# A change to a kernel

A Trainium2 kernel in raw Bass. Each change is traced through the code before it is run; then its result is given, and at the end why.

## The inputs

From the reference program:

~~~python
D_MODEL = 1024
BATCH = 1
SEQ = 256
DEPTH = 1
GRID_W = 64
CTX_LEN = 256
HEAD_DIM = 64
GLA_WIDTH = D_MODEL // 4
RWKV_WIDTH = D_MODEL // 4
SSD_WIDTH = D_MODEL - GLA_WIDTH - RWKV_WIDTH
GLA_HEADS = GLA_WIDTH // HEAD_DIM
GLA_DV = HEAD_DIM
GLA_DK = HEAD_DIM // 2
GLA_KEY_WIDTH = GLA_HEADS * GLA_DK
GLA_GATE_RANK = 16
GLA_GATE_TAU = 16.0
GLA_CHUNK = 16
RWKV_HEADS = RWKV_WIDTH // HEAD_DIM
RWKV_N = HEAD_DIM
RWKV_DECAY_RANK = 32
RWKV_A_RANK = 32
RWKV_GATE_RANK = 64
RWKV_DECAY_SCALE = 0.606531
RWKV_LN_EPS = 64e-5
SSD_HEADS = SSD_WIDTH // HEAD_DIM
SSD_P = HEAD_DIM
SSD_N = 128
SSD_GROUPS = 2
SSD_CONV = 4
SSD_CHUNK = 64
N_EXPERTS = 32
TOP_K = 4
D_FF = D_MODEL
SWIGLU_LIMIT = 7.0
SWIGLU_ALPHA = 1.702
NORM_EPS = 1e-6
GLA_COLS = 2 * GLA_KEY_WIDTH + 2 * GLA_WIDTH + 2 * GLA_GATE_RANK
RWKV_COLS = 3 * RWKV_WIDTH + 2 * RWKV_DECAY_RANK + RWKV_A_RANK + RWKV_GATE_RANK
SSD_XBC = SSD_WIDTH + 2 * SSD_GROUPS * SSD_N
IN_COLS = GLA_COLS + RWKV_COLS + SSD_COLS
~~~

The reference program's inputs, by name, type and shape:

~~~text
x: float32 [1, 256, 1024]
c: float32 [1, 1024]
ctx: float32 [1, 256, 1024]
c_ctx: float32 [1024]
w_ada: float32 [1, 1024, 6144]
b_ada: float32 [1, 6144]
norm1_g: float32 [1, 1024]
norm2_g: float32 [1, 1024]
w_in: float32 [1, 1024, 3280]
gla_gate_w: float32 [1, 2, 16, 128]
gla_gate_b: float32 [1, 2, 128]
gla_norm_g: float32 [1, 4, 64]
rw_mu: float32 [1, 2, 928]
rw_w0: float32 [1, 2, 256]
rw_w2: float32 [1, 2, 32, 256]
rw_a0: float32 [1, 256]
rw_a2: float32 [1, 32, 256]
rw_g2: float32 [1, 64, 256]
rw_kk: float32 [1, 256]
rw_ka: float32 [1, 256]
rw_rk: float32 [1, 4, 64]
rw_lnx_g: float32 [1, 4, 64]
rw_lnx_b: float32 [1, 4, 64]
ssd_conv_w: float32 [1, 4, 1024]
ssd_conv_b: float32 [1, 1024]
ssd_dt_bias: float32 [1, 2, 8]
ssd_a_log: float32 [1, 2, 8]
ssd_d: float32 [1, 8]
ssd_norm_g: float32 [1, 512]
w_out: float32 [1, 1024, 1024]
router_w: float32 [1, 1024, 32]
router_b: float32 [1, 32]
moe_w_gu: float32 [1, 32, 1024, 2048]
moe_b_gu: float32 [1, 32, 2048]
moe_w_down: float32 [1, 32, 1024, 1024]
moe_b_down: float32 [1, 32, 1024]
final_norm_g: float32 [1024]
~~~

## The kernel

This version passes the check below. Parts that the changes do not touch are left out, as marked.

~~~python
from contextlib import ExitStack
import concourse.bass as bass
import numpy as np
from concourse import mybir
from concourse.alu_op_type import AluOpType as ALU
F32 = mybir.dt.float32
I32 = mybir.dt.int32
ACT = mybir.ActivationFunctionType
P = 128
D, L, NT = 1024, 256, 512
KD = D // P
GRID_W = 64
DECAY = 0.606531
E, TOPK, FF, SLOTS = 32, 4, 1024, 64
# ... lines 15 to 22 stand in the diff
EPS = 1e-6
NC_LEVELS = (64, 32, 16, 8, 4, 2, 1)
GLA0, RW0, SSD0, DT0 = 0, 800, 1728, 3264
(C_ID, C_TI, C_ONE, C_TIB, C_TX, C_TXB, C_BTI, C_BTX, C_BTIB, C_BTXB, C_HEAD) = range(11)
C_LEVEL = 11
C_DIAG2 = C_LEVEL + len(NC_LEVELS)
C_GBLK = C_DIAG2 + 1
C_IOTA = C_GBLK + 2
C_SMALL = C_IOTA + 1
C_N = C_SMALL + 3
(S_LT, S_GT, S_LE, S_GE, S_ID) = range(5)
def constants():
# ... lines 35 to 43 left out
    last = np.zeros((P, P))
    last[:, :64] = np.arange(64)
    last[:, 64] = np.arange(P) % E
    last[:, 65] = (np.arange(P) // E + 1) * SLOTS
    last[:, 66] = last[:, 65]
    last[:, 80:96] = u % 32 == np.arange(16)[None, :]
    last[:, 96:128] = u % 32 == np.arange(32)[None, :]
# ... lines 51 to 54 left out
    return np.ascontiguousarray(np.concatenate([np.broadcast_to(b, (P, P)) for b in blocks] + [wide, last, small], 1),
# ... lines 56 to 58 left out
        self.full, self.free, self.at = full, free, {}
# ... lines 60 to 68 left out
        g, _, before, _ = self.at[name]
# ... lines 70 to 74 left out
        g, value, _, _ = self.at[name]
# ... lines 76 to 79 left out
        g, _, before, _ = self.at[name]
        eng.wait_ge(self.free[g], before + parts)
    def emptied(self, eng, name):
        g, _, _, after = self.at[name]
# ... lines 84 to 106 left out
    return sum(n for _, n in ranges_of(g))
def spots():
    at = {}
# ... lines 110 to 192 left out
def hybrid_block(nc, a):
    with ExitStack() as ctx:
        sem = lambda name: ctx.enter_context(nc.semaphore(name))
        arena = ctx.enter_context(nc.sbuf_tensor("arena", [P, WORDS], F32))
        ints = ctx.enter_context(nc.sbuf_tensor("ints", [P, 2 * EXTRA + 8], I32))
        PS = ctx.enter_context(nc.psum_tensor("PS", [P, 8, 512], F32))
        class Area:
            def __init__(self, start, end):
                self.at, self.end = start, end
            def take(self, *shape):
                n = int(np.prod(shape))
                ap = arena[:, self.at:self.at + n]
                self.at += n
                assert self.at <= self.end, (self.at, self.end, shape)
                if len(shape) == 2:
                    ap = ap.rearrange("p (a b) -> p a b", a=shape[0])
                if len(shape) == 3:
                    ap = ap.rearrange("p (a b c) -> p a b c", a=shape[0], b=shape[1])
                if len(shape) == 4:
                    ap = ap.rearrange("p (a b c d) -> p a b c d", a=shape[0], b=shape[1], c=shape[2])
                return ap
        keep = Area(0, WORDS)
# ... lines 215 to 223 left out
        mats = arena[:, mats_at:keep.at]
        dtw_and_next = arena[:, dtw_at:dtw_at + KD * 16 + 16]
# ... lines 226 to 231 left out
        xT, cat = keep.take(KD, L), keep.take(KD, L)
        slots = [None] * 14
        for s in (2, 3, 4, 5, 0, 1):
            slots[s] = keep.take(2048)
        big0 = keep.at - 4096
        u_area = Area(keep.at, WORDS)
# ... lines 238 to 244 left out
        tail = Area(WORDS - 8192, WORDS)
        xtok, hT = tail.take(4, D), tail.take(KD, NT)
        for s in range(2):
            slots[12 + s] = hT.rearrange("p k t -> p (k t)")[:, 2048 * s:2048 * s + 2048]
        sa = Area(scratch0, WORDS - 8192)
        diagR = sa.take(4, P)
        sb_ = Area(scratch0, WORDS - 4096)
# ... lines 252 to 259 left out
        gs_ = Area(sb_.at, WORDS - 4096)
        Sst = sb_.take(2, 512)
        eD, EI, CI, WD = sb_.take(2, 768), sb_.take(2, 512), sb_.take(2, 512), sb_.take(2, 768)
        xa = Area(xw_at, xw_at + 2048)
        gE, gkt = xa.take(2, 256), xa.take(2, P)
        ssq = arena[:, xw_at:xw_at + 1024].rearrange("p (a b) -> p a b", a=4)
        gkw, gvk = gs_.take(2, 256), gs_.take(4, 256)
        gSt = gs_.take(2, 256)
        gcum, qI = gs_.take(2, L), gs_.take(2, L)
        lv, lk = gs_.take(2, 512), gs_.take(2, 512)
        att = gs_.take(4, 2, L)
        gz = att[:, 0:2].rearrange("p h a b -> p (h a) b")
        gzt = att[:, 2:4].rearrange("p h a b -> p (h a) b")
        dt_quarters = gz.rearrange("p a b -> p (a b)")[:, 0:NT]
        gO, gsq = gs_.take(2, L), gs_.take(2, L)
        RWKV_WORDS = 18464
# ... lines 276 to 283 stand in the diff
        PLAIN, TURNED, SERIES = 0, 1, 2
        bm = [low.take(4, 64) for _ in range(2)]
        rp = Area(big0 - 4096, big0)
        lw = rp.take(4, 512)
        kk, ba = rp.take(2, NT), rp.take(2, NT)
        ktmp = [arena[:, big0 + 1024 * i:big0 + 1024 * i + 1024].rearrange("p (a b) -> p a b", a=2) for i in range(2)]
        level_masks = Area(C_LEVEL * P, C_GBLK * P)
        QG = [level_masks.take(4, 2, 64) for _ in range(2)]
        rhop = [ra.take(2, 2, 2, 64) for _ in range(2)]
        Sh = [ra.take(6, 2, 64) for _ in range(2)]
# ... lines 294 to 302 left out
        AR = [AR[d].rearrange("p (i c) x (q t) -> p i c q x t", i=2, q=2) for d in range(2)]
        be = [ra.take(2, P) for _ in range(2)]
        ka = [ra.take(2, P) for _ in range(2)]
        beh = [ra.take(2, P) for _ in range(2)]
        kah = [ra.take(2, P) for _ in range(2)]
        eb = [ra.take(3, 2, P) for _ in range(2)]
        wc = [ra.take(2, 8) for _ in range(2)]
        Vt = ra.take(4, 256)
        oT, bon, rgt = ra.take(2, L), ra.take(2, L), ra.take(2, L)
        assert ra.at <= WORDS
# ... lines 313 to 322 stand in the diff
        this_e = ma.take(SLOTS)
        gates, spos = ma.take(2, E), ma.take(2, E)
        wide = ma.take(2, E + 4)
        lgt = wide[:, :, 0:E]
        top8 = ma.take(2, 8)
        ibase = ma.take(E + EXTRA)
        cand, onehot = ma.take(4), ma.take(EXTRA)
        xpos = ma.take(4)
        after = lambda first, n: Area(first.offset, first.offset + n)
        masks = Area(C_TXB * P, C_IOTA * P)
# ... lines 333 to 335 left out
        factors = after(W2A, 1024)
        ye, actT = factors.take(512), factors.take(4, 2, SLOTS)
        rows = after(csil, 768)
        SW, sel = rows.take(2, L), rows.take(2, 2 * SLOTS)
        gT = after(rtw, 256).take(L)
        small_masks = after(C[:, C_SMALL, :], 256)
        rt1, rt2 = small_masks.take(2, E), small_masks.take(2, E)
        left = small_masks.take(2, E + 4)
        BD = slice(64, 64 + E)
        r2 = sgm[:, 0:L]
# ... lines 346 to 353 stand in the diff
        R = Rounds(round_table(), full, free)
        bank_full = [sem(f"bank_full{g}") for g in range(8)]
        bank_free = [sem(f"bank_free{g}") for g in range(8)]
        Q = Rounds(rwkv_round_table(), bank_full, bank_free)
        named = lambda names: [sem(n) for n in names.split()]
        ident_in = sem("ident_in")
        consts_in, params_in, x_in, mats_in, xT_in = named("consts_in params_in x_in mats_in xT_in")
# ... lines 361 to 368 stand in the diff
        silu_c, squares1, var1, root_ready, diag_ready, mod_ready = named("silu_c squares1 var1 root_ready diag_ready mod_ready")
        conv_init, conv_silu = named("conv_init conv_silu")
        dt_abs, dt_exp, dt_ready, ctx_w, xw_ready = named("dt_abs dt_exp dt_ready ctx_w xw_ready")
        E_ready, w_ready, ssq_ready, sn_std = named("E_ready w_ready ssq_ready sn_std")
        gz_abs, gz_exp, g_ready, gkw_ready, qi_exp, qi_ready = named("gz_abs gz_exp g_ready gkw_ready qi_exp qi_ready")
        lv_arg, lv_exp, lk_ready, level_half, gsq_ready, gn_std, gla_done = named("lv_arg lv_exp lk_ready level_half gsq_ready gn_std gla_done")
        rw_tanh, rz_sig, lw_ready, kk_sq, rw_pre, gate_sig = named(
            "rw_tanh rz_sig lw_ready kk_sq rw_pre gate_sig")
        rw_in, squares_ready, cat_ready = named("rw_in squares_ready cat_ready")
        hats_ready, diag_set, series_set = named("hats_ready diag_set series_set")
# ... lines 379 to 423 left out
        used, n_ada = [], 8
        for g, names in enumerate(W_GROUPS):
            for name in names:
                for j in range(len(PROJ[name])):
                    if name == names[-1] and j == len(PROJ[name]) - 1:
                        used.append(("in", g))
                    for _ in range(ADA_AFTER.get((name, j), 0)):
                        used.append(("ada", n_ada))
                        n_ada += 1
        loads += [streamed(kind, n) for kind, n in (("in", 0), ("in", 1), ("ada", 8), ("ada", 9))]
        loads += [streamed(kind, n + 2) for kind, n in used if n + 2 < (len(W_GROUPS) if kind == "in" else 24)]
        loads += [(2 + n, 1, "out", n) for n in range(4)]
        base = [0] * 14
        holder = [None] * 14
        place, before = {}, {}
        for s, width, kind, n in loads:
            before[kind, n] = sorted({h for h in holder[s:s + width] if h})
            base[s] += 1
            place[kind, n] = (s, base[s])
            for q in range(s, s + width):
                holder[q] = (s, base[s])
        for n in range(0, 8, 2):
            place["ada", n + 1] = place["ada", n]
        def w_in_tile(n):
            s = place["in", n][0]
            lo = {0: big0, 2: big0 - 8192}[s]
# ... lines 450 to 468 stand in the diff
            def slot_wait(kind, n):
                for s, count in before[kind, n]:
                    sp.wait_ge(slot_free[s], count)
            def load_ada(n):
                s = place["ada", n][0]
                slot_wait("ada", n)
                if n < 8:
                    first = arena[:, slots[s].offset:slots[s].offset + 4096]
                    sp.dma_start(first, a["ada_first"][n // 2].rearrange("p k c -> p (k c)")).then_inc(slot_full[s], 16)
                else:
                    sp.dma_start(slots[s], a["ada_rest"][n - 8]).then_inc(slot_full[s], 16)
            sp.dma_start(prm, a["params"]).then_inc(params_in, 16)
            sp.dma_start(Cb(C_ID), a["consts"][:, 0:P]).then_inc(ident_in, 16)
            for n in (0, 2, 4):
                load_ada(n)
            sp.dma_start(xtok, a["tokens"]).then_inc(x_in, 16)
            load_ada(6)
            sp.dma_start(mats, a["mats"]).then_inc(mats_in, 16)
            sp.dma_start(Cb(1, C_N - 1), a["consts"][:, P:]).then_inc(consts_in, 16)
            for s, _, kind, n in loads[4:]:
                if kind == "in":
                    size = KD * width_of(n)
                    slot_wait("in", n)
                    sp.dma_start(w_in_tile(n).rearrange("p k c -> p (k c)"), a["w_in"][w_in_at[n]:w_in_at[n] + P * size].rearrange("(p x) -> p x", p=P))\
                        .then_inc(slot_full[s], 16)
                elif kind == "ada":
# ... lines 495 to 507 stand in the diff
                sp.dma_start(slots[s], a["w_out"][n]).then_inc(slot_full[s], 16)
            sp.wait_ge(cat_ready, 1)
# ... lines 510 to 531 stand in the diff
            def load_group(m, past=False):
# ... lines 533 to 546 stand in the diff
                with sp.Fori(0, extra) as j:
                    e = sp.value_load(ints[0:1, bass.ds(j + 8, 1)], min_val=0, max_val=E - 1)
                    for s in range(PER):
                        r, used = extra_at(j, s)
                        sp.wait_ge(ring_free[r], used)
                        load_slot(r, e, s)
            for i in range(2):
                sp.wait_ge(out_ready, i + 1)
                sp.dma_start(a["out"][0, i * P:(i + 1) * P, :], result[:, i, :]).then_inc(out_done, 16)
            sp.wait_ge(out_done, 32)
# ... lines 557 to 629 left out
        def _(act):
# ... lines 631 to 636 left out
            def inverse_root(dst, src):
                step(act.activation(dst, src, ACT.Ln))
# ... lines 639 to 835 left out
            inverse_root(bon_tmp, bon_tmp).then_inc(root_ready, 1)
            act.activation(small[:, 44:45], Cb(C_ONE)[:, 0:1], ACT.Ln)
            R.arrived(act, "m5")
            for half in range(2):
                rows = slice(64 * half, 64 * half + 64)
                step(act.copy(m5h[rows, :], pair("m5")[rows, 512 * half:512 * half + 512]))
            R.drained("m5", act.copy(m5r[BD, :], pair("m5")[BD, :]))
            R.emptied(act, "n2")
            inverse_root(r2, r2).then_inc(root_ready, 1)
            for k in range(KD):
# ... lines 846 to 854 stand in the diff
            R.drained("hk0", act.copy(by_parity(h2k[:, 0, :]), in_pairs(pair("hk0"))))
            R.arrived(act, "hk1")
            R.drained("hk1", act.copy(by_parity(h2k[:, 1, :]), in_pairs(pair("hk1"))))
            act.activation(small[:, 44:45], Cb(C_ONE)[:, 0:1], ACT.Sigmoid)
            def copy_gathered(half, count, buffer, bank):
                act.wait_ge(gathered, count)
                act.copy(hg[:, buffer, 4 * half:4 * half + 4, :].rearrange("p k t -> p (k t)"), PS[:, bank, :]).then_inc(hg_ready, 1)
            def sigmoid_half(n, half):
                act.wait_ge(glu_ready, n * 2 + (half + 1))
                act.activation(sgm[:, 256 * half:256 * half + 256], glu[:, 256 * half:256 * half + 256], ACT.Sigmoid, scale=ALPHA).then_inc(sig_ready, 1)
            def copy_actT(n, half, src):
                act.wait_ge(actT_done, n * 2 + (half + 1))
                act.copy(actT[:, 2 * half:2 * half + 2].rearrange("p a b c -> p (a b c)"), src).then_inc(actT_ready, 1)
# ... lines 868 to 870 left out
            def expert(m, i, gathers):
                n = m * GROUP + i
# ... lines 873 to 892 left out
            with act.Fori(0, E // GROUP - 1) as m:
                for i in range(GROUP):
                    expert(m, i, True)
            for i in range(GROUP):
                expert(E // GROUP - 1, i, i < 2)
            R.emptied(act, "lst")
            extra = act.value_load(ints[0:1, 0:1], min_val=0, max_val=EXTRA)
            with act.If(extra > 0):
                with act.Fori(0, extra) as j:
# ... lines 902 to 908 left out
        def level_out(dve, i):
# ... lines 910 to 912 left out
            for x in range(2):
                blocks = att[:, 2 * x:2 * x + 2].rearrange("p h a b -> p h (a b)").rearrange("p h (i t) -> p h i t", t=P)
                src = pair(f"l{i}").rearrange("p (h r) -> p h r", h=2)[:, :, 256 * x:256 * x + 256].rearrange("p h (i t) -> p h i t", t=P)
                if i == 0:
                    ins = dve.tensor_tensor(blocks[:, :, 0:4:3, :], src, Cb(C_DIAG2).unsqueeze(1).unsqueeze(1).to_broadcast([P, 2, 2, P]), ALU.mult)
                elif i == 1:
                    ins = dve.tensor_copy(blocks[:, :, 1:3, :], src)
                else:
                    mask = Cb(C_LEVEL + i - 2).bitcast(I32).unsqueeze(1).unsqueeze(1).to_broadcast([P, 2, 2, P])
                    ins = dve.copy_predicated(blocks[:, :, 0:4:3, :], mask, src)
            R.drained(f"l{i}", ins)
        @block.vector
        def _(dve):
# ... lines 926 to 981 left out
            def add_neighbours(dst, src, n, taps, name, last):
                work = []
                for off, wgt in taps:
                    for d_, s_ in zip(rows_of(dst, n), rows_of(src, n)):
# ... lines 986 to 988 left out
                for i, (d_, s_, wgt) in enumerate(work):
                    ins = dve.scalar_tensor_tensor(out=d_, in0=s_, scalar=wgt, in1=d_, op0=ALU.mult, op1=ALU.add)
                    if last and i == len(work) - 1:
# ... lines 992 to 1002 left out
            def shift(name, c, *dsts):
                R.arrived(dve, name)
                for j, (dst, m, n) in enumerate(dsts):
                    src = pair(name)[0:m, 512 * j:512 * j + n]
                    run(dve.tensor_scalar(dst[0:m, :], src, muc[0:m, c + j:c + j + 1], None, ALU.mult))
                    add_neighbours(dst[0:m, :], src, n, [(-1, B(c + j)[0:m, :]), (1, B(8 + c + j)[0:m, :])], name, j == len(dsts) - 1)
# ... lines 1009 to 1117 left out
            def exponents(h):
                e, dc = eD[:, h % 2, :], pair(f"dc{h // 2}")[:, 512 * (h % 2):512 * (h % 2) + 512]
                R.partly(dve, f"dc{h // 2}", 1 + 2 * (h % 2))
                for i, (lo, hi, src, col) in enumerate(((0, 256, dc[:, 0:256], cumc[:, 2, h:h + 1]),
# ... lines 1122 to 1124 left out
                    ins = dve.tensor_scalar(e[:, lo:hi], src, col, 0.0, ALU.subtract, ALU.min)
# ... lines 1126 to 1128 left out
            def weights(h):
# ... lines 1130 to 1136 left out
                for i, (lo, hi, src, col) in enumerate(((0, 256, sf[:, 0:256], dtk[:, 2, h:h + 1]),
# ... lines 1138 to 1140 left out
                    ins = dve.scalar_tensor_tensor(out=w[:, lo:hi], in0=e[:, lo:hi], scalar=col, in1=src, op0=ALU.mult, op1=ALU.mult)
# ... lines 1142 to 1322 left out
            for i in range(2):
                R.arrived(dve, f"w{i}")
                dve.wait_ge(xT_in, 16)
                for j in range(4):
                    k = 4 * i + j
                    ins = dve.scalar_tensor_tensor(out=xT[:, k, :], in0=pair(f"w{i}")[:, L * j:L * j + L], scalar=mod[:, 16 + k, 0:1],
                                                   in1=xT[:, k, :], op0=ALU.mult, op1=ALU.add)
# ... lines 1330 to 1334 left out
                half = flat(xT[:, 4 * i:4 * i + 4, :])
                dve.tensor_tensor(sq2[:, 4 * L * i:4 * L * i + 4 * L], half, half, ALU.mult).then_inc(squares_ready, 1)
# ... lines 1337 to 1339 left out
            for k in range(KD):
                dve.scalar_tensor_tensor(out=h2T[:, k, :], in0=xT[:, k, :], scalar=A2[:, k:k + 1], in1=r2,
# ... lines 1342 to 1371 left out
            def select_pair(first):
                for i in range(2):
                    for b in range(2):
                        ins = dve.tensor_scalar(sel[:, i, SLOTS * b:SLOTS * b + SLOTS], slot_ids, spos[:, i, bass.ds(first + b, 1)], None, ALU.is_equal)
# ... lines 1376 to 1382 left out
            def weigh_tokens(e, pos):
                for i in range(2):
                    ins = dve.tensor_scalar(selw[:, i, :, :], slot_ids.unsqueeze(1).to_broadcast([P, 2, SLOTS]), pos(i), gates[:, i, bass.ds(e, 1)],
                                            ALU.is_equal, ALU.mult)
                    ins.then_inc(selw_ready, 1)
                dve.tensor_copy(this_e[0:2 * E, :], lastc[0:2 * E, bass.ds(e + 96, 1)].to_broadcast([2 * E, SLOTS])).then_inc(te_ready, 1)
            def pos_of(e):
                return lambda i: spos[:, i, bass.ds(e, 1)]
            def activate(n, up_done):
                up_done()
                for half in range(2):
                    cols = slice(256 * half, 256 * half + 256)
                    at = n * 4 + 2 * half
                    by_rest = lambda ap: ap[:, cols].rearrange("p (k q) -> p q k", k=2)
                    of_half = lambda x: PS[:, x, :].rearrange("p (q k) -> p q k", k=4)[:, :, 2 * half:2 * half + 2]
                    dve.tensor_scalar(by_rest(glu), of_half(0), LIMIT, None, ALU.min).then_inc(glu_ready, 1)
                    dve.tensor_scalar(by_rest(lin), of_half(1), LIMIT, -LIMIT, ALU.min, ALU.max).then_inc(moe_vec, 1)
                    dve.wait_ge(glu_ready, n * 2 + (half + 1))
                    dve.wait_ge(moe_vec, at + 1)
                    dve.scalar_tensor_tensor(out=lin[:, cols], in0=lin[:, cols], scalar=1.0, in1=glu[:, cols], op0=ALU.add, op1=ALU.mult).then_inc(moe_vec, 1)
                    dve.wait_ge(moe_vec, at + 2)
                    dve.wait_ge(sig_ready, n * 2 + (half + 1))
                    dve.tensor_tensor(act_[:, cols], lin[:, cols], sgm[:, cols], ALU.mult).then_inc(act_ready, 1)
# ... lines 1406 to 1412 stand in the diff
                    dve.wait_ge(selT_done, n + 1)
                    weigh_tokens(n + 1, pos_of(n + 1))
                if selects:
                    dve.wait_ge(gathered, n + 3)
# ... lines 1417 to 1423 stand in the diff
                dve.wait_ge(selT_done, j + E)
                for i in range(2):
                    dve.tensor_scalar(xpos[:, i:i + 1], spos[:, i, bass.ds(e, 1)], ibase[:, bass.ds(j + E, 1)], None, ALU.subtract).then_inc(extra_pos, 1)
                dve.wait_ge(extra_pos, j * 2 + 2)
                for i in range(2):
# ... lines 1429 to 1438 stand in the diff
            dve.wait_ge(late_in, 48)
            R.emptied(dve, "m5")
            dve.tensor_tensor(bdn[BD, :], bdn[BD, :], m5r[BD, :], ALU.mult).then_inc(bias_gated, 1)
            dve.wait_ge(gathered, 2)
            select_pair(2)
            def overflow_places():
                R.arrived(dve, "idx")
                R.drained("idx", dve.tensor_copy(cd[:, 1:2], pair("idx", 1)[0:96, :]))
                R.emptied(dve, "idx")
                dve.tensor_scalar(onehot[0:96, :], lastc[0:96, 0:EXTRA], cd[:, 1:2], cd[:, 0:1], ALU.is_equal, ALU.mult).then_inc(onehot_ready, 1)
# ... lines 1449 to 1454 left out
            LAST = E // GROUP - 1
            with dve.Fori(0, AHEAD) as m:
                for i in range(GROUP):
                    expert(m, i, True, i % 2 == 1)
            for i in range(GROUP):
                expert(AHEAD, i, True, i % 2 == 1)
            with dve.Fori(AHEAD + 1, LAST) as m:
                for i in range(GROUP):
                    expert(m, i, True, i % 2 == 1, None, True)
            for i in range(GROUP):
                expert(LAST, i, i < GROUP - 1, False, (None, None, overflow_places, overflow_list)[i], True)
# ... lines 1466 to 1470 left out
            with dve.If(extra > 0):
                with dve.Fori(0, extra) as j:
                    e = dve.value_load(ints[0:1, bass.ds(j + 8, 1)], min_val=0, max_val=E - 1)
# ... lines 1474 to 1483 left out
        def _(pe):
            owed = []
            def mm(out, lhsT, rhs, start=True, stop=True, skip=False):
                ins = pe.matmul(out, lhsT, rhs, start=start, stop=stop, skip_group_check=skip)
                return ins
# ... lines 1489 to 1498 left out
            def modulation(n):
# ... lines 1500 to 1504 left out
                for j in range(4):
                    at = slots[s].offset + 512 * j + (2048 * (n % 2) if n < 8 else 0)
                    ins = mm(pair(f"ada{i}")[32 * j:32 * j + 32, 0:512], csil[:, n % 8, :], arena[:, at:at + 512],
                             start=n % 8 == 0, stop=n % 8 == 7, skip=True)
                    if j < 3:
                        pay(ins)
                if n % 8 < 7:
                    if n >= 8 or n % 2:
                        ins.then_inc(slot_free[s], 1)
                else:
                    R.filled(f"ada{i}", ins)
                    owed.append(slot_free[s])
# ... lines 1517 to 1546 left out
            for k in range(KD):
                j = k % 4
                w = dtw_and_next[:, 16 * k:16 * k + 32]
                ins = mm(pair("dtp")[32 * j:32 * j + 32, 0:512], w, hT[:, k, :], start=k < 4, stop=k >= 4, skip=True)
# ... lines 1551 to 1558 left out
            def project_in(name, j, ks=range(KD)):
# ... lines 1560 to 1573 left out
                if j == tiles - 1:
                    R.filled(name, ins)
                    if name == names[-1]:
                        owed.append(slot_free[s])
# ... lines 1578 to 1581 left out
            def level(i, part):
# ... lines 1583 to 1589 left out
                src = KQ if i == 0 else lk[:, (i - 1) % 2, :].rearrange("p (x t) -> p x t", x=2)
                for s in range(2):
                    t = 1 - s if i == 1 else s
                    for hh in range(2):
                        rows = slice(32 * (2 * part + hh), 32 * (2 * part + hh) + 32)
                        at = 512 * hh + 256 * part + s * P
                        ins = mm(pair(name)[:, at:at + P], src[rows, 0, s * P:s * P + P], src[rows, 1, t * P:t * P + P])
# ... lines 1597 to 1600 left out
            def values_by_token(name):
                R.claim(pe, name)
                src = gvT if name == "gvt" else vT
                for t in range(4):
                    for c in range(2):
                        ins = pe.transpose(pair(name)[:, 256 * t + c * P:256 * t + c * P + P], src[:, c, t * P:t * P + P], ident)
# ... lines 1607 to 1715 left out
            for q in range(2):
                for p in range(2):
                    h = 2 * q + p
                    for t in range(2):
                        mm(pair("go")[64 * p:64 * p + 64, 256 * q:256 * q + 256], gvk[:, 2 + t, 64 * h:64 * h + 64], att[:, h, t, :],
                           start=t == 0, stop=False, skip=True)
                for d in range(2):
                    ins = mm(pair("go")[:, 256 * q:256 * q + 256], gSt[:, d, P * q:P * q + P], qI[:, d, :], start=False, stop=d == 1, skip=True)
# ... lines 1724 to 1744 left out
            def head_pair(q):
                R.claim(pe, f"yp{q}")
                for hh in range(2):
# ... lines 1748 to 1752 left out
                    mm(out[:, 0:256], x2_, w[:, 0:256], stop=False, skip=True)
                    mm(out[:, 128:256], x3_, w[:, 256:384], start=False, stop=False, skip=True)
                    mm(out[:, 0:128], x2_, w[:, 384:512], start=False, stop=False, skip=True)
                    mm(out[:, 0:256], x3_, w[:, 512:768], start=False, stop=False, skip=True)
                    mm(out[:, 0:256], Sst[:, 0, 64 * h:64 * h + 64], ci[:, 0:256], start=False, stop=False, skip=True)
                    ins = mm(out[:, 0:256], Sst[:, 1, 64 * h:64 * h + 64], ci[:, 256:512], start=False, skip=True)
# ... lines 1759 to 1844 left out
            def tokens(s):
                for d in range(2):
# ... lines 1847 to 1849 left out
                    for x, src in enumerate((beh[d], kah[d])):
                        for c in range(2):
                            ins = pe.transpose(bank(name)[:, 256 * x + c * P:256 * x + c * P + P], src[:, c, :], ident)
# ... lines 1853 to 1870 left out
            def double(s, j, d):
# ... lines 1872 to 1881 left out
                for r, u in tiles:
                    mm(out(r, u)[:, :, SERIES, :], ident[halves(r), halves(r)], XT[d][halves(r), s % 2, u, :, SERIES, :], stop=False, skip=True)
                for m in range(2):
                    if j < DOUBLINGS - 1:
                        for r, u in tiles:
                            x = XT[d][halves(r), s % 2, u, m]
                            mm(out(r, u)[:, m, PLAIN, :], x[:, TURNED, :], x[:, PLAIN, :], start=False, stop=False, skip=True)
                    first = TURNED if j < DOUBLINGS - 2 else SERIES
                    for r, u in tiles:
                        x = XT[d][halves(r), s % 2, u, m]
                        ins = mm(out(r, u)[:, m, first:SERIES + 1, :], x[:, PLAIN, :], x[:, first:SERIES + 1, :], start=False, stop=m == 1, skip=True)
# ... lines 1893 to 1919 left out
            def updates(s):
                for d in range(2):
# ... lines 1922 to 1924 left out
                    for c in range(2):
                        for x in range(2):
                            for p in range(2):
                                for q in range(2):
                                    h = 2 * c + p
                                    mv = QG[d][halves(q), o_of(h), 0, :] if x else Vt[halves(q), tt, 64 * h:64 * h + 64]
                                    ins = mm(out[halves(p), q, 64 * c:64 * c + 64], bt_of(s, d, 1 - x, q, h), mv, start=x == 0, stop=x == 1, skip=True)
# ... lines 1932 to 1942 left out
            def outputs(s):
                for d in range(2):
# ... lines 1945 to 1947 left out
                    for c in range(2):
# ... lines 1949 to 1952 left out
                        for x in range(2):
                            for p in range(2):
                                for q in range(2):
                                    h = 2 * c + p
                                    st = QG[d][halves(q), o_of(h), 0, :] if x else Vt[halves(q), tt, 64 * h:64 * h + 64]
                                    ins = mm(out[halves(p), q, P + 64 * c:P + 64 * c + 64], st, (mb if x else mk)[d][halves(q), s - 2, o_of(h), :],
                                             start=x == 0, stop=x == 1, skip=True)
# ... lines 1960 to 2014 left out
            for tt in (2, 3):
                for q in range(2):
                    for c in range(2):
                        at = L * c + P * (tt - 2) + 64 * q
                        for d in range(2):
                            s = TILE_ORDER[d].index(tt)
                            i = 2 * s + (q if d == 0 else 1 - q)
                            for p in range(2):
                                ins = mm(bank("ro")[halves(p), at:at + 64], state(d, i)[halves(p), c, :], rhop[d][halves(p), s - 2, q, c, :],
                                         start=d == 0, stop=d == 1, skip=True)
            Q.filled("ro", ins)
            def project(i, tiles_k):
                for k in tiles_k:
# ... lines 2028 to 2030 left out
                    w = slots[s].rearrange("p (k c) -> p k c", k=2)[:, k % 2, :]
                    for j in range(4):
                        m = 4 * i + j
                        ins = mm(pair(f"w{i}")[:, L * j:L * j + L], w[:, m * P:m * P + P], cat[:, k, :],
                                 start=k == 4 and j % 2 == 0, stop=k == 3, skip=True)
# ... lines 2036 to 2051 left out
            owed.extend(slot_free[2 + n] for n in range(4))
# ... lines 2053 to 2068 left out
            def residual(t):
                R.claim(pe, f"xk{t}")
                for k in range(KD):
                    ins = mm(pair(f"xk{t}")[:, k * P:k * P + P], xT[:, k, t * P:t * P + P], ident, start=k % 4 == 0, stop=False, skip=True)
                R.filled(f"xk{t}", ins)
            def by_token(t):
                R.claim(pe, f"hk{t}")
                for k in range(KD):
                    ins = pe.transpose(pair(f"hk{t}")[:, k * P:k * P + P], h2T[:, k, t * P:t * P + P], ident)
# ... lines 2078 to 2081 left out
            for k in range(KD):
                pe.wait_ge(h2_ready, k + 1)
                j = k % 4
                ins = mm(pair("rt")[32 * j:32 * j + 32, 0:L], rtw[:, k, :], h2T[:, k, :], start=k < 4, stop=k >= 4, skip=True)
# ... lines 2086 to 2100 left out
            def scatter(buffer, ts, last=False):
                for t in ts:
                    for half in range(2):
                        rows = slice(64 * half, 64 * half + 64)
                        ins = mm(PS[:, 4 + 2 * t + half, :], SW[rows, buffer, t * P:t * P + P], ye[rows, :], start=False, stop=last, skip=True)
                return ins
            def weighted_bias(t):
                pe.wait_ge(bias_gated, 1)
                for half in range(2):
                    mm(PS[:, 4 + 2 * t + half, :], gT[BD, t * P:t * P + P], bdn[BD, 512 * half:512 * half + 512], start=False, stop=False, skip=True)
            def keep_warm(n):
                for _ in range(n):
                    mm(PS[:, 2, 0:P], ident, ident)
            def gather(half, bank):
                for k in range(4):
# ... lines 2116 to 2135 stand in the diff
                    if k == 3:
# ... lines 2137 to 2144 stand in the diff
                    ins = pe.transpose(PS[:, 3, t * P:t * P + P], selw[:, t, :, :].rearrange("p a b -> p (a b)"), ident)
                ins.then_inc(selT_done, 1)
            def turn(n, half, dst):
                pe.wait_ge(act_ready, n * 2 + (half + 1))
                if half == 0:
                    pe.wait_ge(sw_ready, n + 2)
# ... lines 2151 to 2168 stand in the diff
                n = m * GROUP + i
                at = lambda s: ring_at(m, i, s, past)
                first = isinstance(m, int) and n == 0
                def scatter_before():
                    if not first:
                        pe.wait_ge(ye_ready, n + 1)
                        pe.wait_ge(sw_ready, n + 1)
                        scatter((i + 1) % 2, (0,))
                    select_back(n)
                if i % 2 == 0:
                    pe.wait_ge(hg_ready, n + (1 if first else 2))
                up(n, at, lambda k: hg[:, i // 2, k, SLOTS * (i % 2):SLOTS * (i % 2) + SLOTS], scatter_before, first)
                if opening:
                    opening()
                if not first:
                    scatter((i + 1) % 2, (1,))
                turn(n, 0, PS[:, 3, 0:256])
                if closing:
                    closing()
                if gathers:
                    if i % 2 == 0:
                        pe.wait_ge(sel_ready, n * 2 + 8)
# ... lines 2191 to 2197 stand in the diff
                n = j + E
                at = lambda s: extra_at(j, s)
                pe.wait_ge(ye_ready, n + 1)
                pe.wait_ge(sw_ready, n + 1)
                scatter(1, (0, 1))
                select_back(n)
                pe.wait_ge(sel_ready, j * 2 + (2 * E + 2))
                for k in range(KD):
                    for t in range(2):
                        ins = mm(PS[:, 2, SLOTS * k:SLOTS * k + SLOTS], h2k[:, t, k * P:k * P + P], sel[:, t, 0:SLOTS], start=t == 0, stop=t == 1)
# ... lines 2208 to 2213 left out
                down(n, at)
            def gates_by_expert():
# ... lines 2216 to 2219 left out
                pe.wait_ge(late_in, 48)
                pe.wait_ge(gates_ready, 1)
                for t in range(2):
                    ins = mm(bank_of("gt")[BD, t * P:t * P + P], gates[:, t, :], ident, skip=True)
# ... lines 2224 to 2241 left out
            LAST = E // GROUP - 1
# ... lines 2243 to 2246 left out
            with pe.Fori(1, AHEAD) as m:
                for i in range(GROUP):
                    expert(m, i, True)
            for i in range(GROUP):
                expert(AHEAD, i, True)
            with pe.Fori(AHEAD + 1, LAST) as m:
                for i in range(GROUP):
                    expert(m, i, True, past=True)
            for i in range(GROUP):
# ... lines 2256 to 2258 left out
            with pe.If(extra > 0):
                pe.wait_ge(fg_ready, 2)
                with pe.Fori(0, extra) as j:
# ... lines 2262 to 2264 left out
            for t in range(2):
                scatter(1, (t,), last=True).then_inc(scattered, 1)
_KEPT = ["moe_w_gu", "moe_b_gu", "moe_w_down", "moe_b_down"]
def lay_out(inputs):
# ... lines 2269 to 2294 left out
    xT = one["x"].T.reshape(KD, P, L).transpose(1, 0, 2)
    ada = by_rows(w_ada)
    laid = dict(consts=constants(), params=params, mats=mats, tokens=tokens, xT=xT,
# ... lines 2298 to 2317 left out
~~~

## The check

Each version is built for the chip and then run in the instruction-level simulator with its race detector on. The run must end, and the outputs must be finite and agree with the reference within bounds. A version can fail by a data race, a semaphore race, a deadlock, NaN or inf, wrong values, a read of memory that it has not written, or a refusal by the build. The simulator fills memory that was never written with NaN and refuses most reads of bytes that still belong to an earlier tile.

## Change 1, to the kernel above

~~~diff
--- before.py
+++ after.py
@@ -15,8 +15,8 @@
 LOWEST = -3.0e38
 EXTRA = L * TOPK // SLOTS
 WORDS = 53152
-RING = 8
-PER = 6
+RING = 4
+PER = 3
 GROUP = 4
 AHEAD = 5
 LIMIT, ALPHA = 7.0, 1.702
@@ -276,8 +276,6 @@
         ra = Area(WORDS - RWKV_WORDS, WORDS)
         early_at = WORDS - RWKV_WORDS - 2 * 4096
         assert early_at >= after_rwkv_inputs
-        first_blocks = Area(early_at, WORDS - RWKV_WORDS)
-        first_blocks = [first_blocks.take(4096) for _ in range(2)]
         low = Area(big0, big0 + 4096)
         XT = [low.take(2, 4, 192) for _ in range(2)]
         XT = [XT[d].rearrange("p i (u m) (x t) -> p i u m x t", u=2, x=3) for d in range(2)]
@@ -313,10 +311,10 @@
         osq = Z[0].rearrange("p i o x k -> p (i o x k)")[:, 0:512]
         bon_tmp = eb[0].rearrange("p a b c -> p (a b c)")[:, 0:512]
         ma, mb_ = Area(big0 + 4096, early_at), Area(WORDS - RWKV_WORDS, WORDS)
+        h2T_at = mb_.at
         h2T = mb_.take(KD, L)
-        mb_.take(2048)
-        after_cat = mb_.take(4096)
-        held = [mb_.take(4096) for _ in range(2)]
+        mb_.take(6144)
+        held = mb_.take(8192)
         hg = mb_.take(2, KD, 2 * SLOTS)
         h2k, bgrow = ma.take(2, D), ma.take(FF)
         bdn, m5r, fgr = bgrow, hg[:, 1].rearrange("p k t -> p (k t)"), hg[:, 0].rearrange("p k t -> p (k t)")
@@ -346,8 +344,8 @@
         partial = glu[:, 0:L]
         msk3 = act_[:, 0:192].rearrange("p (a b) -> p a b", a=2)
         sq2 = h2k.rearrange("p a b -> p (a b)")
-        ring_start = first_blocks + [slots[0], after_cat, slots[2], slots[4]] + [xT.rearrange("p k t -> p (k t)"), h2T.rearrange("p k t -> p (k t)")]
-        ring = [arena[:, ap.offset:ap.offset + 4096] for ap in ring_start] + held
+        ring_start = (early_at, slots[4].offset, xT.offset, h2T_at, held.offset)
+        ring = [arena[:, at:at + 8192] for at in ring_start]
         result = ring[0][:, 0:2 * D].rearrange("p (a b) -> p a b", a=2)
         full = [sem(f"pair_full{g}") for g in range(5)]
         free = [sem(f"pair_free{g}") for g in range(5)]
@@ -361,8 +359,8 @@
         late_in = sem("late_in")
         zeroed = sem("zeroed")
         slot_full = {s: sem(f"slot_full{s}") for s in (0, 1, 2, 3, 4, 5, 12, 13)}
-        ring_full = [sem(f"ring_full{r}") for r in range(RING + 2)]
-        ring_free = [sem(f"ring_free{r}") for r in range(RING + 2)]
+        ring_full = [sem(f"ring_full{r}") for r in range(RING + 1)]
+        ring_free = [sem(f"ring_free{r}") for r in range(RING + 1)]
         slot_free = {s: sem(f"slot_free{s}") for s in (0, 1, 2, 3, 4, 5, 12, 13)}
         vec_step, act_step, moe_vec = named("vec_step act_step moe_vec")
         pool_step, kk_norm = named("pool_step kk_norm")
@@ -450,19 +448,19 @@
             w = width_of(n)
             return arena[:, lo:lo + KD * w].rearrange("p (k c) -> p k c", k=KD)
         w_in_at = [sum(P * KD * width_of(b) for b in range(g)) for g in range(len(W_GROUPS))]
-        gu_k = a["moe_w_gu"][0].rearrange("e (j p i) c -> e j p (i c)", p=P, i=2)
-        dn_k = a["moe_w_down"][0].rearrange("e (j p i) c -> e j p (i c)", p=P, i=4)
+        gu_k = a["moe_w_gu"][0].rearrange("e (j p i) c -> e j p (i c)", p=P, i=4)
+        dn_k = a["moe_w_down"][0].rearrange("e (p i) c -> e p (i c)", p=P)
         def ring_at(m, i, s, past=False):
             q = PER * i + s
             r, used = q % RING, q // RING
             here = isinstance(m, int) and m == AHEAD
-            if here and q in (4, 5):
-                return RING + q - 4, 0
-            if r in (4, 5) and (here or past):
+            if here and q == 2:
+                return RING, 0
+            if r == 2 and (here or past):
                 used -= 1
             return r, m * 3 + used
         def extra_at(j, s):
-            return s, j + (E * PER // RING - (1 if s in (4, 5) else 0))
+            return s, j + (E * PER // RING - (1 if s == 2 else 0))
         block = ctx.enter_context(nc.Block())
         @block.sync
         def _(sp):
@@ -495,13 +493,12 @@
                     load_ada(n)
             sp.dma_start(xT, a["xT"]).then_inc(xT_in, 16)
             def load_slot(r, e, s):
-                src = gu_k[bass.ds(e, 1), s, :, :] if s < 4 else dn_k[bass.ds(e, 1), s - 4, :, :]
+                src = gu_k[bass.ds(e, 1), s, :, :] if s < 2 else dn_k[bass.ds(e, 1), :, :]
                 sp.dma_start(ring[r], src.rearrange("a p c -> p (a c)")).then_inc(ring_full[r], 16)
             for n in range(4):
                 if n == 2:
                     sp.wait_ge(ssq_ready, 1)
-                    for q in range(2):
-                        load_slot(q, 0, q)
+                    load_slot(0, 0, 0)
                     sp.wait_ge(rw_in, 8)
                 s = place["out", n][0]
                 slot_wait("out", n)
@@ -510,22 +507,22 @@
             for x in range(2):
                 sp.dma_start(bgrow[32 * x:32 * x + E, :], a["moe_b_gu"][0, :, FF * x:FF * x + FF]).then_inc(late_in, 16)
             sp.dma_start(bdn[BD, 0:D], a["moe_b_down"][0]).then_inc(late_in, 16)
-            for q in range(2, PER * GROUP):
+            load_slot(RING, AHEAD * GROUP, 2)
+            for q in range(1, PER * GROUP):
                 r, used = q % RING, q // RING
-                if q == 4:
-                    for x in range(2):
-                        load_slot(RING + x, AHEAD * GROUP, 4 + x)
                 if used:
                     sp.wait_ge(ring_free[r], used)
-                elif r in (4, 5):
-                    for x in range(2):
-                        sp.wait_ge(slot_free[2 * r - 6 + x], base[2 * r - 6 + x])
-                elif r == 6:
+                elif r == 1:
+                    for s in (4, 5):
+                        sp.wait_ge(slot_free[s], base[s])
+                elif r == 2:
+                    for s in (2, 3):
+                        sp.wait_ge(slot_free[s], base[s])
                     R.emptied(sp, "n2")
                     sp.wait_ge(h2_scaled, KD)
                     R.arrived(sp, "xk0")
                     R.arrived(sp, "xk1")
-                elif r == 7:
+                elif r == 3:
                     R.arrived(sp, "hk0")
                     R.arrived(sp, "hk1")
                 load_slot(r, q // PER, q % PER)
@@ -533,14 +530,20 @@
                 for i in range(GROUP):
                     for s in range(PER):
                         r, used = ring_at(m, i, s, past)
-                        if r < RING:
-                            sp.wait_ge(ring_free[r], used)
+                        if r == RING:
+                            continue
+                        sp.wait_ge(ring_free[r], used)
+                        if isinstance(m, int) and m * GROUP + i == E - 1 and s == 2:
+                            for h in range(2):
+                                sp.dma_start(ring[r][:, 4096 * h:4096 * h + 4096], dn_k[E - 1, :, 4096 * h:4096 * h + 4096]).then_inc(ring_full[r], 16)
+                        else:
                             load_slot(r, m * GROUP + i, s)
             with sp.Fori(1, AHEAD) as m:
                 load_group(m)
             load_group(AHEAD)
-            with sp.Fori(AHEAD + 1, E // GROUP) as m:
+            with sp.Fori(AHEAD + 1, E // GROUP - 1) as m:
                 load_group(m, True)
+            load_group(E // GROUP - 1, True)
             R.emptied(sp, "lst")
             extra = sp.value_load(ints[0:1, 0:1], min_val=0, max_val=EXTRA)
             with sp.If(extra > 0):
@@ -846,9 +849,9 @@
                 act.wait_ge(h2_scaled, k + 1)
                 act.activation(h2T[:, k, :], h2T[:, k, :], ACT.Identity, bias=mod[:, 24 + k, 0:1]).then_inc(h2_ready, 1)
             def by_parity(ap):
-                return ap.rearrange("p (j i q) -> p j i q", j=4, i=2)
+                return ap.rearrange("p (j i q) -> p j i q", j=2, i=4)
             def in_pairs(ap):
-                return ap.rearrange("p (j q i) -> p j i q", j=4, i=2)
+                return ap.rearrange("p (j q i) -> p j i q", j=2, i=4)
             act.wait_ge(rt_max, 1)
             act.activation(rt1, rt1, ACT.Exp).then_inc(rt_exp, 1)
             R.arrived(act, "hk0")
@@ -1406,7 +1409,7 @@
             def expert(m, i, weighs, selects, closing=None, past=False):
                 n = m * GROUP + i
                 def up_done():
-                    r, used = ring_at(m, i, 3, past)
+                    r, used = ring_at(m, i, 1, past)
                     dve.wait_ge(ring_free[r], used + 1)
                 activate(n, up_done)
                 if weighs:
@@ -1417,7 +1420,7 @@
                     select_pair(n + 3)
                 if closing:
                     closing()
-                r, used = ring_at(m, i, 5, past)
+                r, used = ring_at(m, i, 2, past)
                 dve.wait_ge(ring_free[r], used + 1)
                 dve.tensor_tensor(ye, PS[:, 3, :], m5h, ALU.mult).then_inc(ye_ready, 1)
             def extra_expert(j, e):
@@ -1429,10 +1432,10 @@
                     dve.tensor_scalar(sel[:, i, 0:SLOTS], slot_ids, xpos[:, i:i + 1], None, ALU.is_equal).then_inc(sel_ready, 1)
                 weigh_tokens(e, lambda i: xpos[:, i:i + 1])
                 def up_done():
-                    r, used = extra_at(j, 3)
+                    r, used = extra_at(j, 1)
                     dve.wait_ge(ring_free[r], used + 1)
                 activate(j + E, up_done)
-                r, used = extra_at(j, 5)
+                r, used = extra_at(j, 2)
                 dve.wait_ge(ring_free[r], used + 1)
                 dve.tensor_tensor(ye, PS[:, 3, :], m5h, ALU.mult).then_inc(ye_ready, 1)
             weigh_tokens(0, pos_of(0))
@@ -2116,20 +2119,24 @@
                     for t in range(2):
                         ins = mm(PS[:, bank, P * k:P * k + P], h2k[:, t, (4 * half + k) * P:(4 * half + k) * P + P], sel[:, t, :], start=t == 0, stop=t == 1)
                 ins.then_inc(gathered, 1)
+            def by_fours(ap):
+                return ap.rearrange("p (q k) -> p q k", k=4)
+            def half_of(ap, half):
+                return ap.rearrange("p (q h k) -> p h q k", h=2, k=4)[:, half]
             def up(n, at, hidden, between, by_halves=False):
                 for k in range(KD):
-                    r, used = at(k // 2)
-                    if k % 2 == 0:
+                    r, used = at(k // 4)
+                    if k % 4 == 0:
                         pe.wait_ge(ring_full[r], used * 16 + 16)
                     if by_halves and k == 4:
                         pe.wait_ge(hg_ready, n + 2)
                         between()
-                    w = ring[r][:, 2048 * (k % 2):2048 * (k % 2) + 2048]
+                    w = ring[r][:, 2048 * (k % 4):2048 * (k % 4) + 2048]
                     for x in range(2):
                         for half in range(2):
-                            ins = mm(PS[64 * half:64 * half + 64, x, :], hidden(k),
-                                     w[:, 1024 * x + 512 * half:1024 * x + 512 * half + 512], start=k == 0, stop=k == 7, skip=True)
-                    if k % 2 == 1:
+                            ins = mm(by_fours(PS[64 * half:64 * half + 64, x, :]), hidden(k),
+                                     half_of(w[:, 1024 * x:1024 * x + 1024], half), start=k == 0, stop=k == 7, skip=True)
+                    if k % 4 == 3:
                         ins.then_inc(ring_free[r], 1)
                     if k == 0 and not by_halves:
                         between()
@@ -2137,8 +2144,8 @@
                         pe.wait_ge(te_ready, n + 1)
                         for x in range(2):
                             for half in range(2):
-                                mm(PS[64 * half:64 * half + 64, x, :], this_e[32 * x:32 * x + E, :],
-                                   bgrow[32 * x:32 * x + E, 512 * half:512 * half + 512], start=False, stop=False, skip=True)
+                                mm(by_fours(PS[64 * half:64 * half + 64, x, :]), this_e[32 * x:32 * x + E, :],
+                                   half_of(bgrow[32 * x:32 * x + E, :], half), start=False, stop=False, skip=True)
             def select_back(n):
                 pe.wait_ge(selw_ready, n * 2 + 2)
                 for t in range(2):
@@ -2151,18 +2158,19 @@
                 for c in range(2):
                     ins = pe.transpose(dst[:, c * P:c * P + P], act_[:, (2 * half + c) * P:(2 * half + c + 1) * P], ident)
                 ins.then_inc(actT_done, 1)
-            def down(n, at, between=None):
+            def down(n, at, between=None, last=False):
+                r, used = at(2)
+                w = ring[r].rearrange("p (i c) -> p i c", i=8)
                 for h in range(2):
-                    r, used = at(4 + h)
-                    pe.wait_ge(ring_full[r], used * 16 + 16)
-                    w = ring[r].rearrange("p (k c) -> p k c", k=4)
+                    pe.wait_ge(ring_full[r], used * 16 + (16 + 16 * h if last else 16))
                     for k in range(4):
                         if h == 0 and k % 2 == 0:
                             pe.wait_ge(actT_ready, n * 2 + (k // 2 + 1))
                         for half in range(2):
-                            ins = mm(PS[64 * half:64 * half + 64, 3, :], actT[:, k, h, :], w[:, k, 512 * half:512 * half + 512],
+                            ins = mm(PS[64 * half:64 * half + 64, 3, :], actT[:, k, h, :], w[:, 4 * h + k, 512 * half:512 * half + 512],
                                      start=h == 0 and k == 0, stop=h == 1 and k == 3, skip=True)
-                    ins.then_inc(ring_free[r], 1)
+                    if h == 1:
+                        ins.then_inc(ring_free[r], 1)
                     if h == 0 and between:
                         between()
             def expert(m, i, gathers, opening=None, closing=None, past=False):
@@ -2191,7 +2199,8 @@
                     pe.wait_ge(hg_ready, n + 2)
                     gather(i % 2, 2)
                 turn(n, 1, PS[:, 0, 0:256])
-                down(n, at, final_gains if isinstance(m, int) and n == E - 1 else None)
+                last = isinstance(m, int) and n == E - 1
+                down(n, at, final_gains if last else None, last)
             def final_gains():
                 spread_columns(PS[:, 0:2, :].rearrange("p a b -> p (a b)"), lambda k: pc[:, 80 + k:81 + k]).then_inc(fg_ready, 1)
             def extra_expert(j):
~~~

### Trace

1. Hunks in order.
   - Constants: RING 8→4, PER 6→3.
   - `first_blocks` removed.
   - `mb_` area: h2T, then 6144, then `held` 8192.
   - `ring` is now five views of 8192 words.
   - `ring_full`/`ring_free` have 5 entries.
   - `gu_k` uses i=4; `dn_k` becomes (p i). `ring_at` and `extra_at` are renumbered.
   - SP: `load_slot`, the first loads, slot waits, `load_group`, and the last group peeled off with a split DMA.
   - ACT: `by_parity`/`in_pairs` use j=2, i=4.
   - DVE: waits use parts 1 and 2.
   - PE: `up` has strided operands in banks 0 and 1; `down` uses one slot and bank 3; a `last` flag is added.

2. Does each 8192-word view cover the intended bytes?
   - `early_at` = 53152-18464-8192 = 26496, and the view ends at 34688, where the RWKV area starts.
   - `keep` takes xT, cat (2048 each), then slots 2,3,4,5,0,1. `xT.offset` therefore covers xT, cat, slots 2 and 3; `slots[4].offset` covers slots 4, 5, 0 and 1.
   - `h2T_at` covers 2048+6144. `held` is 8192, and hg (2048) ends at 18432 of 18464.
   - `hg` keeps its former place, and there is no overlap.

3. Are the first overwrites ordered?
   - Slots 0 and 1 and the 4096 words after cat were formerly loaded as q=2 and q=3 with no wait of their own after `sp.wait_ge(cat_ready, 1)`. The new loads also come after it.
   - Ring 1 additionally waits `slot_free[4]`, `slot_free[5]`.
   - Ring 2 waits slots 2 and 3, then n2, `h2_scaled`, xk0 and xk1, the former waits for slots 2-3 and for xT/cat together.
   - Ring 3 waits hk0 and hk1, as the old h2T slot did.
   - Slot 0's early load sits behind `ssq_ready` and targets the two former first blocks.
   - The `held` load still follows `cat_ready`. These regions keep their guards.

4. Can these SP waits block the projection or the norm? xk and hk come from PE work before any printed `ring_full` wait, and the w_out loads were issued before. SP holds nothing that PE needs there, so no cycle appears.

5. Slot numbering.
   - A group has 12 parts over 4 slots, three uses each, matching `m * 3 + used`.
   - First group: q=0..3 have used 0; q=4 waits `ring_free[0]>=1`; q=11 is slot 3, used 2.
   - Group 5: q=2 maps to slot 4, used 0. q=6 is slot 2 with used 15+1-1=15. Slot 2's last use in group 4 is 12+2=14, whose release makes 15. The count closes.
   - Group 6: q=2 gives 18-1=17. Group 5's q=10 was 16, so this is consecutive.
   - Group 7: q=11 is slot 3, used 23.
   - Extras: slots 0 and 1 start at 24, slot 2 at 23, agreeing with 32*3/4=24 less one.

6. Releases. `up` increments at k=3 and k=7, for parts 0 and 1. DVE waits on part 1 plus one, hence after k=7's last matmul. `down` increments only at h=1, and DVE waits on part 2 before reading bank 3. Each part is released once.

7. Do the gate/up rows match the hidden rows? `gu_k` puts feature 512j+4p+i at partition p, block i of part j. `in_pairs` reads (j q i) and `by_parity` writes (j i q), so h2k block 4j+i column q is feature 512j+4q+i. `up` reads slot k//4, block k%4. They match. The copy's two views are both [128,2,4,128].

8. Do the activation columns match the down rows?
   - `half_of` selects column 8q+4h+k; `by_fours` writes it to PSUM column 4q+k on partitions 64h.
   - `activate` puts it at act column 128k+q, and the transpose puts it at `actT[q, k, h, :]`.
   - `dn_k` places row 8p+i at block i, and `down` uses block 4h+k. Row 8q+4h+k on both sides.
   - The bias uses the same `half_of` on 1024-wide `bgrow`.
   - Output and moving operand are both [.,128,4], 512 columns inside one bank, with partitions from dim 0. Legal, though short runs may be slower.

9. Shapes of the DMAs. A gate/up part is [1,128,8192], and a down part `dn_k[bass.ds(e,1), :, :]` is also [1,128,8192]; both flatten to [128,8192]. The last expert's `dn_k[E - 1, :, 4096 * h:...]` is [128,4096], matching its destination half. Descriptor counts are small. `m` is an int in the peeled group, so the tests on `m` are Python tests.

10. The split load.
    - For m=7, i=3, s=2: r=3, used=23. SP waits `ring_free[3]>=23` once, then issues two DMAs, both `.then_inc(ring_full[r], 16)`, with no wait between them.
    - The semaphore starts at 23*16=368 and ends at 400.
    - PE waits `used * 16 + (16 + 16 * h if last else 16)`: 384 for h=0, 400 for h=1.

11. Question: does 384 mean that the first half landed? Both DMAs are issued from SP and spread over 16 engines, each engine posting +1 independently. The Trainium skill's DMA page says completion is not FIFO per issuing engine, and that when two DMAs in flight share a semaphore a wait for the earlier one's count can pass on the later one's increments. Fifteen increments of the first plus one of the second give 384. The h=0 matmuls then read `w[:, 0..3]` while one engine's partitions may be stale. 400 is sound, since it needs both.

12. Does anything else order the first half before the read? `actT_ready` orders only ACT's copies. No other semaphore is raised by the first DMA. Elsewhere `late_in` is waited for at 48 and `out_done` at 32 by SP, their totals. Other ring loads have a `ring_free` wait before each reuse, and PE releases a slot only after its full wait. The intermediate wait of 384 is new in kind.

13. Extras afterwards. Slot 3 is not used by `extra_at` (slots 0..2), so its extra 16 disturbs no later count. `result` lies in slot 0, as before.

14. Weighing. Layout, slot counts and initial waits close. What remains is the wait at 384 on `ring_full[3]`, which increments of two unordered DMAs can satisfy. It is reached on every run, in expert 31's `down`. A detector judging waits should report a semaphore race, with the related unordered read of the half behind it. A pass would need the simulator to treat the two SP DMAs as completing in order. The forecast is a semaphore race.

Verdict before the run: it fails with a semaphore race (chance of passing: 30 in 100).

### Result

The version failed with a semaphore race.

~~~text
SemaphoreRace: PE (I-7520) waits for semaphore $145 ring_full3 >= 384, which can be met by SP (I-322) (incremented it to 384) and also by SP (I-323) (incremented it to 400): on hardware the wait may pass after either.
~~~

## Trying a fix

Steps 10 and 11 found this: the PE wait on `ring_full3` at 384 is the h=0 wait, and SP's I-322 and I-323 are the two halves. The second half needs its own semaphore, since merely waiting for 400 would discard the split's purpose.

~~~diff
--- before.py
+++ after.py
@@ -362,4 +362,5 @@
         ring_full = [sem(f"ring_full{r}") for r in range(RING + 1)]
         ring_free = [sem(f"ring_free{r}") for r in range(RING + 1)]
+        last_down = sem("last_down")
         slot_free = {s: sem(f"slot_free{s}") for s in (0, 1, 2, 3, 4, 5, 12, 13)}
         vec_step, act_step, moe_vec = named("vec_step act_step moe_vec")
@@ -536,5 +537,5 @@
                         if isinstance(m, int) and m * GROUP + i == E - 1 and s == 2:
                             for h in range(2):
-                                sp.dma_start(ring[r][:, 4096 * h:4096 * h + 4096], dn_k[E - 1, :, 4096 * h:4096 * h + 4096]).then_inc(ring_full[r], 16)
+                                sp.dma_start(ring[r][:, 4096 * h:4096 * h + 4096], dn_k[E - 1, :, 4096 * h:4096 * h + 4096]).then_inc(last_down if h else ring_full[r], 16)
                         else:
                             load_slot(r, m * GROUP + i, s)
@@ -2163,5 +2164,8 @@
                 w = ring[r].rearrange("p (i c) -> p i c", i=8)
                 for h in range(2):
-                    pe.wait_ge(ring_full[r], used * 16 + (16 + 16 * h if last else 16))
+                    if last and h == 1:
+                        pe.wait_ge(last_down, 16)
+                    else:
+                        pe.wait_ge(ring_full[r], used * 16 + 16)
                     for k in range(4):
                         if h == 0 and k % 2 == 0:
~~~

Only the first half now raises `ring_full[3]` from 368 to 384, and only the second raises `last_down` to 16, so each wait counts one DMA. Both still follow the `ring_free[3]` wait. One semaphore is added, while `ring_full` and `ring_free` together fell from 20 to 10. The extras skip slot 3, so its final count of 384 harms nothing. A second fault hidden behind the race remains the main risk, a small one because layouts and guards close. Chance of passing: 88 in 100.

The patched version passed the check.

The run confirms that one semaphore per half cures the fault: no other DMA can lift the counts those waits test, and no other error appeared in the check (the patched version was not run on a chip). The early start on the first half is kept, at the price of one more semaphore. The other printed totals, `late_in` at 48 and `out_done` at 32, need no mending.

## Why change 1 failed

The deciding rule is in the Trainium skill's DMA page: up to 16 engines add one each independently, so two DMAs in flight on one semaphore can fill the earlier one's count. On a chip the first four blocks of `w` could be read stale, an effect that page records on trn2. Before the change each half of the down weights had its own ring slot and semaphore.

The trace in hindsight. The trace's forecast was right, by the true cause; steps 10 and 11 decided it, and they hold when recounted. One side detail is false. Step 3 says "the 4096 words after cat were formerly loaded as q=2 and q=3" together with slots 0 and 1; q=3 was `after_cat`, which lies in `mb_`, 4096 words past its start, while the words directly after `cat` are slots 2 and 3. Its conclusion stands. Step 4 leaned partly on left-out PE lines. The patched version's pass supports the closings on layout, counts and first overwrites as far as the simulator checks them.

To carry over. When one slot's load is split into two DMAs so that compute can start on the first part, check that no unordered DMA can lift the count which the early wait tests. Give the second DMA its own semaphore, or order it after the early wait or after the first DMA's increments. On a shared semaphore without such an order, only the full total is safe.
